# A change to a kernel

A Trainium2 kernel in Tile. Each change is traced through the code before it is run; then its result is given, and at the end why.

## The inputs

From the reference program:

~~~python
D_MODEL = 1024
BATCH = 1
SEQ = 256
DEPTH = 2
N_A_LAYERS = (DEPTH + 1) // 2
N_C_LAYERS = DEPTH // 2
D_FF = 4 * D_MODEL
EPS = 1e-6
NEG = -1e30
CONV_WIDTH = D_MODEL // 2
CONV_GROUPS = 8
CONV_K = 3
MLA_HEADS = 8
MLA_NOPE = 64
MLA_ROPE = 32
MLA_V = 64
MLA_KV_RANK = 256
MLA_Q_RANK = 3 * MLA_KV_RANK
ROPE_THETA = 10000.0
MLA_Q_BLOCK = 128
A_IN = 3 * CONV_WIDTH + MLA_Q_RANK + MLA_KV_RANK + MLA_ROPE
A_MIX = CONV_WIDTH + MLA_HEADS * MLA_V
NSA_HEADS = 16
NSA_GROUPS = 4
NSA_REP = NSA_HEADS // NSA_GROUPS
NSA_DH = 64
CMP_LEN = 32
CMP_STRIDE = 16
SLC_LEN = 64
N_SEL = 16
WINDOW = 512
NSA_Q_BLOCK = 32
FORCE_BONUS = 1e4
KV_W = NSA_GROUPS * NSA_DH
C_MIX = NSA_HEADS * NSA_DH
C_IN = C_MIX + 6 * KV_W + 3 * NSA_HEADS
kernel_name = "hybrid_shortconv_mla_nsa_trunk"
_drawn_inputs = setup_inputs
def setup_inputs(seed: int = 0) -> dict:
    key = jax.random.key(seed)
    ks = jax.random.split(key, 24)
    nA, nC, D = N_A_LAYERS, N_C_LAYERS, D_MODEL
    gain = lambda k, shape: 1.0 + _normal(k, shape, 0.05)
    return {
        "x": _normal(ks[0], (BATCH, SEQ, D), 1.0),
        "norm_mix_pre": gain(ks[1], (DEPTH, D)),
        "norm_mix_post": gain(ks[2], (DEPTH, D)),
        "norm_mlp_pre": gain(ks[3], (DEPTH, D)),
        "norm_mlp_post": gain(ks[4], (DEPTH, D)),
        "mlp_w1": _normal(ks[5], (DEPTH, D, D_FF), D ** -0.5),
        "mlp_w2": _normal(ks[6], (DEPTH, D_FF, D), D_FF ** -0.5),
        "a_w_in": _normal(ks[7], (nA, D, A_IN), D ** -0.5),
        "a_conv_w": _normal(ks[8], (nA, CONV_K, CONV_WIDTH), CONV_K ** -0.5),
        "a_q_norm": gain(ks[9], (nA, MLA_Q_RANK)),
        "a_w_q_up": _normal(ks[10], (nA, MLA_Q_RANK, MLA_HEADS * (MLA_NOPE + MLA_ROPE)), MLA_Q_RANK ** -0.5),
        "a_kv_norm": gain(ks[11], (nA, MLA_KV_RANK)),
        "a_w_kv_up": _normal(ks[12], (nA, MLA_KV_RANK, MLA_HEADS * (MLA_NOPE + MLA_V)), MLA_KV_RANK ** -0.5),
        "a_w_out": _normal(ks[13], (nA, A_MIX, D), A_MIX ** -0.5),
        "c_w_in": _normal(ks[14], (nC, D, C_IN), D ** -0.5),
        "c_cmp_pe_k": _normal(ks[15], (nC, CMP_LEN, NSA_DH), 0.1),
        "c_cmp_w1_k": _normal(ks[16], (nC, CMP_LEN, NSA_DH, NSA_DH), (CMP_LEN * NSA_DH) ** -0.5),
        "c_cmp_w2_k": _normal(ks[17], (nC, NSA_DH, NSA_DH), NSA_DH ** -0.5),
        "c_cmp_pe_v": _normal(ks[18], (nC, CMP_LEN, NSA_DH), 0.1),
        "c_cmp_w1_v": _normal(ks[19], (nC, CMP_LEN, NSA_DH, NSA_DH), (CMP_LEN * NSA_DH) ** -0.5),
        "c_cmp_w2_v": _normal(ks[20], (nC, NSA_DH, NSA_DH), NSA_DH ** -0.5),
        "c_w_out": _normal(ks[21], (nC, C_MIX, D), C_MIX ** -0.5),
    }
def setup_inputs(seed=0):
    import zlib
    import numpy as np
    out = dict(_drawn_inputs(seed))
    spreads = {}
    factors = {'a_q_norm': 7.798, 'a_kv_norm': 4.996, 'c_cmp_pe_k': 8.0}
    for name, (base, spread) in spreads.items():
        noise = np.random.default_rng([zlib.crc32(name.encode()), seed]).standard_normal(out[name].shape)
        drawn = base * np.exp(spread * noise) if base else spread * noise
        out[name] = __import__('jax').numpy.asarray(drawn.astype(out[name].dtype))
    for name, factor in factors.items():
        out[name] = (out[name] * factor).astype(out[name].dtype)
    return out
~~~

## The kernel

This version passes the check below. Parts that the changes do not touch are left out, as marked.

~~~python
import heapq
from contextlib import ExitStack
import numpy as np
import concourse.bass as bass
import concourse.tile as tile
from concourse import mybir
from concourse._compat import with_exitstack
F32 = mybir.dt.float32
F32R = mybir.dt.float32r
AF = mybir.ActivationFunctionType
OP = mybir.AluOpType
AX = mybir.AxisListType
PSUM = bass.MemoryType.PSUM
P = 128
S = 256
D = 1024
EPS = 1e-6
NEG = -1e30
BIG = 3e38
A_HEADS = 8
C_HEADS = 16
GRP = 4
REP = 4
DH = 64
# ... lines 25 to 30 stand in the diff
        self.cp = ctx.enter_context(tc.tile_pool(name="consts", bufs=1))
        self.mp = ctx.enter_context(tc.tile_pool(name="main", bufs=1))
        self.wp = ctx.enter_context(tc.tile_pool(name="weights", bufs=1))
        self.pa = ctx.enter_context(tc.tile_pool(name="acc", bufs=2, space=PSUM))
        self.pt = ctx.enter_context(tc.tile_pool(name="trp", bufs=2, space=PSUM))
        self.pool_no = 0
        self.tmp = []
        self.clk, self.pend, self.seq, self.busy = 0.0, [], 0, False
    def tick(self, ns):
        self.clk += ns
        if self.busy:
            return
        while self.pend and self.pend[0][0] <= self.clk:
            self.pop()
    def pop(self):
        _, _, fn = heapq.heappop(self.pend)
        was, self.busy = self.busy, True
        fn()
        self.busy = was
    def defer(self, ns, fn):
        heapq.heappush(self.pend, (self.clk + ns, self.seq, fn))
        self.seq += 1
    def rxof(self, rx, t):
        self.need(lambda: rx[t] is not None)
        return rx[t]
    def need(self, ready):
        while not ready():
            self.pop()
    def flush(self):
        while self.pend:
            self.pop()
    def mm(self, ps, a, b, start, stop, passes=1):
        self.nc.tensor.matmul(ps, a, b, start=start, stop=stop)
        n = 1
        for d in b.shape[1:]:
            n *= d
        self.tick(passes * max(25.0, n / 2.4 + 2.5))
    def tr(self, dst, src):
        self.nc.tensor.transpose(dst, src, self.ident)
        self.tick(109.0)
    def tr_r(self, dst, src):
        self.nc.tensor.transpose(dst.bitcast(F32R), src, self.ident_r)
        self.tick(56.0)
    def mm3(self, ps, x, w, start, stop):
        (xh, xl), (wh, wl) = x, w
        self.mm(ps, xh, wh, start, False)
        self.mm(ps, xh, wl, False, False)
        self.mm(ps, xl, wh, False, stop)
    def pool(self, name, **kw):
        self.pool_no += 1
        return self.tc.tile_pool(name=f"{name}{self.pool_no}", bufs=1, reuse_waits="tile", **kw)
    def small(self, w, tag, bufs=4):
        return self.mp.tile([P, w], F32, name=tag, tag=tag, bufs=bufs)
    def scratch(self, tag):
        return self.mp.tile([P, 512], F32, name=tag, tag=tag, bufs={"sq": 1, "pst": 2}[tag])
    def trp(self):
        return self.pt.tile([P, 4, P], F32, name="tr", tag="tr", bufs=2)
# ... lines 88 to 102 left out
    def chunk(self, ap, k, n, pool_hi=False, extra=False):
        nc = self.nc
        raw = self.wp.tile([P, 1024], F32, name="raw", tag="raw", bufs=4)[:, :k * n]
        nc.sync.dma_start(raw, ap)
        pool, tag, bufs = (self.xp, "x", XB) if extra else (self.wp, "w", WB)
        hi = pool.tile([P, 1024], F32R, name=tag + "hi", tag=tag + "hi", bufs=bufs)[:, :k * n]
        lo = pool.tile([P, 1024], F32R, name=tag + "lo", tag=tag + "lo", bufs=bufs)[:, :k * n]
        m = k * n // 2
        for i in range(2):
            sl = slice(i * m, (i + 1) * m)
            if pool_hi:
                nc.gpsimd.tensor_scalar(hi[:, sl], raw[:, sl], 1.0, 1.0, OP.mult, OP.mult)
            else:
                nc.scalar.activation(hi[:, sl], raw[:, sl], AF.Copy)
            nc.vector.tensor_tensor(lo[:, sl], raw[:, sl], hi[:, sl].bitcast(F32), op=OP.subtract)
        return hi.rearrange("p (k n) -> p k n", k=k), lo.rearrange("p (k n) -> p k n", k=k)
    def acc(self, i):
        return self.pa.tile([P, 512], F32, name=f"acc{i % 2}", tag=f"acc{i % 2}", bufs=2)
# ... lines 121 to 124 left out
    def kstep(self, ps, x, t, kt, w, i, first, last):
        self.mm3(ps, self.xslice(x, t, kt), (w[0][:, i, :], w[1][:, i, :]), first, last)
    def chunks(self, wname, j, cs, k, n, pool_hi=False, extra=0):
        return [self.chunk(self.A[wname][j, c], k, n, pool_hi, i < extra) for i, c in enumerate(cs)]
    def group(self, x, wname, j, nkt, n, epi, side, k=2, order=(0, 1), cs=None, major="t"):
        for _ in self.group_steps(x, wname, j, nkt, n, epi, side, k, order, cs, major):
            pass
    def group_steps(self, x, wname, j, nkt, n, epi, side, k=2, order=(0, 1), cs=None, major="t"):
        if cs is None:
            cs = self.chunks(wname, j, range(nkt // k), k, n)
        ps = {}
        if major == "t":
            seq = [(t, kt) for t in order for kt in range(nkt)]
        else:
            seq = [(t, c * k + i) for c in range(nkt // k) for t in order for i in range(k)]
        for t, kt in seq:
            if t not in ps:
                ps[t] = self.acc(side)[:, :n]
            self.kstep(ps[t], x, t, kt, cs[kt // k], kt % k, kt == 0, kt == nkt - 1)
            if kt == nkt - 1:
                epi(t, ps[t])
            yield
# ... lines 147 to 153 left out
        for hi, lo, src, gcol in parts:
            nc.scalar.activation(hi, src, AF.Copy, scale=gcol)
        for hi, lo, src, gcol in parts:
            nc.vector.scalar_tensor_tensor(lo, src, gcol, hi.bitcast(F32), OP.mult, OP.subtract)
    def transposed(self, src, gcols, res, q, new=None, n=4):
        new = new or self.xt_tile
        h, l = new("h"), new("l")
        ps = self.trp()
# ... lines 162 to 165 left out
    def xnorm(self, t):
        ms = self.small(2, "ms")
        for i in range(2):
            self.nc.scalar.activation(self.scratch("sq"), self.X[t][:, i * 512:(i + 1) * 512], AF.Square,
                                      scale=1.0 / 32.0, accum_out=ms[:, i:i + 1])
        return self.rstd_of((ms[:, 0:1], ms[:, 1:2]), EPS, "rx")
    def finish(self, t, ps, ms, cg, gp, idx, x, rx):
        nc = self.nc
        with self.tc.high_priority():
            sl = slice(cg * 512, (cg + 1) * 512)
# ... lines 176 to 182 left out
            for i in range(2):
                sl = slice(i * 512, (i + 1) * 512)
# ... lines 185 to 196 left out
    def gain_post(self, i):
        g = self.mp.tile([P, D], F32, name="gpost", tag="gpost", bufs=1)
        self.nc.sync.dma_start(g, self.A["gpost"][i:i + 1, :].to_broadcast([P, D]))
        return g
    def two_sided(self, x, wname, nkt, fin, k=2, tail=4, head=None, ahead=None):
        W = self.A[wname]
        ps = [[None, None], [None, None]]
        begun = set()
        if head is not None:
            ps[0], done = head
            begun |= {(0, 0), (0, 1)}
        else:
            done = 0
        def steps(c, cg, t, w):
            if ps[cg][t] is None:
                ps[cg][t] = self.acc(cg)
            for i in range(k):
                kt = c * k + i
                self.kstep(ps[cg][t], x, t, kt, w, i, (cg, t) not in begun, kt == nkt - 1)
                begun.add((cg, t))
        body = (nkt - tail) // k
        for c in range(body):
            for cg in range(2):
                if cg == 0 and c < done:
                    continue
                w = self.chunk(W[cg, c], k, 512)
                for t in range(2):
                    steps(c, cg, t, w)
        cs = [(c, cg, self.chunk(W[cg, c], k, 512)) for cg in range(2) for c in range(body, nkt // k)]
        if ahead is not None:
            ahead()
        for t in range(2):
            ms = self.small(2, "ms")
            for c, cg, w in cs:
                steps(c, cg, t, w)
                if c == nkt // k - 1:
                    fin(t, ps[cg][t], ms, cg)
    def w1_ahead(self, layer):
        self.open_extra()
        self.ahead = self.chunks(f"w1_{layer}", 0, range(4), 2, 512, extra=XB)
    def mlp(self, layer, x, rx, fin):
        nc, A = self.nc, self.A
# ... lines 239 to 267 left out
    def mixer_a(self, x, rx, fin):
        nc, A = self.nc, self.A
        with ExitStack() as st:
# ... lines 271 to 285 left out
            with self.pool("lc") as cpool:
# ... lines 287 to 321 left out
                qT = lp.tile([96, A_HEADS, S], F32, name="qT")
                kT = lp.tile([96, A_HEADS, S], F32, name="kT")
                ready = {}
                def heads_t(src, dst, j, t, name):
                    def fn():
                        pt = self.trp()
# ... lines 328 to 336 left out
                def epi_q(j):
                    def epi(t, ps):
                        q4 = qs[t][:, 4 * j:4 * j + 4, :]
                        p4 = ps.rearrange("p (h d) -> p h d", h=4)
                        qr = lp.tile([P, 128], F32, name="qr", tag="qr", bufs=2).rearrange("p (h d) -> p h d", h=4)
                        nc.scalar.activation(qr, p4[:, :, 64:96], AF.Copy, scale=rq[t])
                        nc.scalar.activation(q4[:, :, 0:64], p4[:, :, 0:64], AF.Copy, scale=rq[t])
                        self.rope(q4[:, :, 64:96], qr, rope_t[:, t], 4)
                        self.defer(3500.0, heads_t(qs, qT, j, t, "q"))
                    return epi
                def epi_k(t, ps):
                    nc.scalar.activation(ks[t][:, :, 0:64], ps.rearrange("p (h d) -> p h d", h=8), AF.Copy,
                                         scale=rkv[t])
                def epi_v(t, ps):
                    nc.vector.tensor_scalar(vs[t], ps.rearrange("p (h d) -> p h d", h=8), rkv[t], None, OP.mult)
                self.open_extra()
                cs = self.start(x)
# ... lines 354 to 367 left out
            mixT = [[None, None], [None, None]]
            mla = [[ap.tile([P, 4, P], F32R, name=f"ml{c}{t}") for c in "hl"] for t in range(2)]
            yps = [None]
            def head_qk(h):
                pr = []
                sc = pp.tile([P, 512], F32, name="sc", tag="sc", bufs=1)
                sps = [sc[:, 0:128], sc[:, 128:384]]
                for t in range(2):
                    self.need(lambda: ("q", h // 4, t) in ready and ("k", h // 4, t) in ready)
                    self.mm(sps[t], qT[:, h, t * P:(t + 1) * P], kT[:, h, :(t + 1) * P], True, True, 4)
                for t in range(2):
                    nk = (t + 1) * P
                    nm, sm, rs = self.small(1, "nm"), self.small(1, "sm"), self.small(1, "rs")
                    pb = ap.tile([P, nk], F32, name=f"pb{t}", tag=f"pb{t}", bufs=2)
                    nc.vector.tensor_tensor_reduce(pb, sps[t], mask[:, 256 - nk:], -1.0, BIG, OP.add, OP.min, nm)
                    nc.scalar.activation(pb, pb, AF.Exp, bias=nm, scale=-1.0, accum_out=sm)
                    nc.vector.reciprocal(rs, sm)
                    nc.gpsimd.tensor_scalar(pb, pb, rs, 1.0, OP.mult, OP.mult)
                    pr.append(pb)
                self.defer(3400.0, lambda: head_t(h, pr))
# ... lines 388 to 395 left out
            def head_pv(h, psb):
                if h % 2 == 0:
                    yps[0] = pp.tile([P, 512], F32, name="yp", tag="yp", bufs=1)[:, :256]
# ... lines 399 to 413 left out
            def epi_hv(t, ps):
                u = ap.tile([P, 512], F32, name="cu", tag="cu", bufs=2)
                nc.vector.scalar_tensor_tensor(u, ps, self.rxof(rx, t), gcs[t], OP.mult, OP.mult)
                def later():
                    pt = self.trp()
# ... lines 419 to 423 left out
            def epi_gb(t, ps):
# ... lines 425 to 433 left out
                def later():
                    pt = self.trp()
# ... lines 436 to 441 left out
                    nc.vector.tensor_tensor(ml, cv, mh.bitcast(F32), op=OP.subtract)
                    mixT[t][1] = (mh, ml)
                self.defer(1500.0, later)
            self.group(x, "a_in", 3, 8, 512, epi_gb, 1)
            gp = self.gain_post(0)
            self.two_sided(mixT, "a_out", 8, lambda *a: fin(*a, gp), ahead=lambda: self.w1_ahead(0))
    def rope(self, dst, src, tab, h):
# ... lines 449 to 452 left out
        x1, x2 = src[:, :, 0:16], src[:, :, 16:32]
        nc.gpsimd.tensor_tensor(a[:, :, 0:16], x2, sin, op=OP.mult)
        nc.gpsimd.tensor_tensor(a[:, :, 16:32], x1, sin, op=OP.mult)
        nc.vector.tensor_tensor(dst[:, :, 0:16], x1, cos, op=OP.mult)
        nc.vector.tensor_tensor(dst[:, :, 16:32], x2, cos, op=OP.mult)
        nc.vector.tensor_tensor(dst[:, :, 0:16], dst[:, :, 0:16], a[:, :, 0:16], op=OP.subtract)
        nc.vector.tensor_tensor(dst[:, :, 16:32], dst[:, :, 16:32], a[:, :, 16:32], op=OP.add)
    def compress_blocks(self, pool, pp, z, tok, t):
        nc = self.nc
        pt = self.trp()
        for g in range(GRP):
            self.tr(pt[:, g, :], tok[:, g, :])
        nc.scalar.activation(z[0:64, 0:4, t * P:(t + 1) * P], pt[0:64], AF.Copy)
        lo = max(t * P - 1, 0)
        nc.vector.tensor_copy(z[64:128, 0:4, lo:(t + 1) * P - 1], pt[64:128, :, 1 - t:])
    def compress(self, pool, pp, z, w1, name, hout):
        nc = self.nc
        ph = pp.tile([P, 512], F32, name="sc", tag="sc", bufs=2)
        for i in range(16):
            self.mm(ph[0:64, 0:75], w1[:, i, :], z[:, :, 2 * i:2 * i + 225:16], i == 0, i == 15, 4)
        b = pool.tile([64, 1], F32, name=name + "b")
        nc.vector.tensor_copy(b, ph[0:64, 60:61])
        xx = pool.tile([64, 60], F32, name=name + "x")
        nc.vector.tensor_scalar(xx, ph[0:64, 0:60], b, None, OP.add)
        y = pool.tile([64, 60], F32, name=name + "y")
        nc.vector.tensor_tensor(y, xx, xx, op=OP.mult)
        nc.vector.tensor_scalar(y, y, 0.044715, 1.0, OP.mult, OP.add)
        nc.vector.tensor_tensor(y, y, xx, op=OP.mult)
        nc.scalar.activation(y, y, AF.Exp, scale=-2.0 * 0.7978845608028654)
        nc.vector.tensor_scalar(y, y, 1.0, None, OP.add)
        nc.vector.reciprocal(y, y)
        hout(xx.rearrange("p (g n) -> p g n", g=GRP), y.rearrange("p (g n) -> p g n", g=GRP))
    def mixer_c(self, x, rx, fin):
        nc, A = self.nc, self.A
        with ExitStack() as st:
            lp = st.enter_context(self.pool("ca"))
            pp = st.enter_context(self.pool("caps", space=PSUM))
            cbias = lp.tile([P, 2, C_HEADS, 16], F32, name="cbias")
            has = lp.tile([P, 2], F32, name="has")
            kTh = lp.tile([P, GRP, 2, 2, P], F32R, name="kTh")
            kTl = lp.tile([P, GRP, 2, 2, P], F32R, name="kTl")
            vh = [lp.tile([P, 4, 256], F32R, name=f"vh{t}") for t in range(2)]
            vl = [lp.tile([P, 4, 256], F32R, name=f"vl{t}") for t in range(2)]
            for v in vh + vl:
                nc.gpsimd.memset(v[:, :, 64:192].bitcast(F32), 0.0)
            kc = lp.tile([P, GRP, 2, 16], F32R, name="kc")
# ... lines 499 to 505 stand in the diff
            def rq_of(t):
                if rq[t] is None:
                    rq[t] = self.mp.tile([P, 1], F32, name=f"rq8{t}")
                    nc.vector.tensor_scalar(rq[t], self.rxof(rx, t), 0.125, None, OP.mult)
                return rq[t]
            with self.pool("cmp") as kp:
                tok = [kp.tile([P, 8, P], F32, name=f"tok{t}") for t in range(2)]
                w1 = [kp.tile([P, 16, 64], F32, name="cw1_" + n) for n in "kv"]
                z = [kp.tile([P, 5, S], F32, name="z_" + n) for n in "kv"]
                w2k = kp.tile([64, P], F32, name="w2k")
                w2v = kp.tile([64, 64], F32, name="w2v")
                hk = kp.tile([64, GRP, NCMP], F32, name="hk")
                hv = kp.tile([64, GRP, 3, 16], F32, name="hv")
                nc.gpsimd.memset(hv, 0.0)
                left = [0]
                def epi_c(t, ps):
                    src = ps.rearrange("p (b d) -> p b d", b=8)[:, :, None, :].to_broadcast([P, 8, 2, 64])
                    nc.scalar.activation(tok[t].rearrange("p b (c d) -> p b c d", c=2), src, AF.Copy, scale=self.rxof(rx, t))
                    for i in range(2):
                        def fn(i=i):
                            self.compress_blocks(kp, pp, z[i], tok[t][:, 4 * i:4 * i + 4, :], t)
# ... lines 527 to 529 left out
                def fold(i):
                    if i == 0:
                        self.compress(kp, pp, z[0], w1[0], "ck", out_k)
                        self.defer(3500.0, last_k)
                    else:
                        self.compress(kp, pp, z[1], w1[1], "cv", out_v)
                        self.defer(3500.0, last_v)
                def out_k(xx, y):
                    nc.vector.tensor_tensor(hk, xx, y, op=OP.mult)
                def out_v(xx, y):
                    for c in range(3):
                        nc.vector.tensor_tensor(hv[:, :, c, 0:NCMP], xx, y, op=OP.mult)
                def last_k():
                    ph = pp.tile([P, 512], F32, name="sc", tag="sc", bufs=2)
                    self.mm(ph[:, 0:60], w2k, hk.rearrange("p g n -> p (g n)"), True, True, 4)
                    pk = ph[:, 0:60].rearrange("p (g n) -> p g n", g=GRP)
                    nc.scalar.activation(kc[:, :, 0, 0:NCMP], pk, AF.Copy)
                    nc.vector.tensor_tensor(kc[:, :, 1, 0:NCMP], pk, kc[:, :, 0, 0:NCMP].bitcast(F32),
                                            op=OP.subtract)
                    left[0] += 1
                def last_v():
                    ph = pp.tile([P, 512], F32, name="sc", tag="sc", bufs=2)
                    for g in range(GRP):
                        self.mm(ph[0:48, g * 64:(g + 1) * 64], hv[:, g].rearrange("p c n -> p (c n)"), w2v,
                                True, True, 4)
                    for par in range(2):
                        dst = vcs.rearrange("p (a b) d -> p a b d", b=2)[:, :, par, 64 * par:64 * par + 64]
                        src = ph[0:48, 0:256].rearrange("p (a b d) -> p a b d", a=2, b=2)[:, :, par, :]
                        nc.scalar.activation(dst, src, AF.Copy)
                        nc.vector.tensor_tensor(dst[32:48], src[32:48], dst[32:48].bitcast(F32), op=OP.subtract)
                    left[0] += 1
                def epi_k(t, ps):
                    p8 = ps.rearrange("p (b d) -> p b d", b=8)
                    h = kp.tile([P, 8, 2, 64], F32R, name="kdh", tag="kdh", bufs=1)
                    l = kp.tile([P, 8, 2, 64], F32R, name="kdl", tag="kdl", bufs=1)
                    nc.scalar.activation(h, p8[:, :, None, :].to_broadcast([P, 8, 2, 64]), AF.Copy, scale=self.rxof(rx, t))
                    for c in range(2):
                        nc.vector.scalar_tensor_tensor(l[:, :, c, :], p8, self.rxof(rx, t), h[:, :, c, :].bitcast(F32),
                                                       OP.mult, OP.subtract)
                    def later(src, dst, br):
                        pt = self.trp()
                        for g in range(GRP):
                            self.tr_r(pt[:, g, :], src[:, br * 4 + g].rearrange("p c d -> p (c d)"))
                        if br == 0:
                            nc.scalar.activation(dst[:, :, br, t, :], pt, AF.Copy)
                        else:
                            nc.vector.tensor_copy(dst[:, :, br, t, :], pt)
                        left[0] += 1
                    for i, (src, dst) in enumerate(((h, kTh), (l, kTl))):
                        for br in range(2):
                            self.defer(2200.0 + 1200.0 * i + 600.0 * br,
                                       lambda src=src, dst=dst, br=br: later(src, dst, br))
                def epi_v(br):
                    def epi(t, ps):
                        p4 = ps[:, 0:256].rearrange("p (a b d) -> p a b d", a=2, b=2)
                        h4 = vh[t][:, 2 * br:2 * br + 2].rearrange("p a (c d) -> p a c d", c=4)
                        l4 = vl[t][:, 2 * br:2 * br + 2].rearrange("p a (c d) -> p a c d", c=4)
                        nc.scalar.activation(h4[:, :, 0:4:3, :], p4, AF.Copy, scale=self.rxof(rx, t))
                        for b in range(2):
                            nc.vector.scalar_tensor_tensor(l4[:, :, 3 * b, :], p4[:, :, b, :], self.rxof(rx, t),
                                                           h4[:, :, 3 * b, :].bitcast(F32), OP.mult, OP.subtract)
                        if br == 0:
                            epi_g(t, ps[:, 256:304])
                    return epi
                def epi_g(t, ps):
                    e = kp.tile([P, 48], F32, name="ge", tag="ge", bufs=1)
                    nc.scalar.activation(e, ps, AF.Copy, scale=self.rxof(rx, t))
                    nc.scalar.activation(e, e, AF.Exp, scale=-1.0)
                    nc.vector.tensor_scalar(e, e, 1.0, None, OP.add)
                    g2 = gates[t].rearrange("p a b -> p (a b)")
                    nc.vector.reciprocal(g2, e)
                    nc.vector.tensor_scalar(g2[:, 0:16], g2[:, 0:16], has[:, t:t + 1], None, OP.mult)
                cs = self.ahead
                for i, n in enumerate("kv"):
                    nc.sync.dma_start(w1[i], A["cw1_" + n])
                    nc.sync.dma_start(z[i][:, 4, :], A["pe_" + n])
                nc.sync.dma_start(w2k, A["w2k"])
                nc.sync.dma_start(w2v, A["w2v"])
                nc.sync.dma_start(has, A["has"])
                nc.sync.dma_start(cbias, A["cbias"])
                self.group(x, "c_in", 0, 8, 512, epi_c, 0, cs=cs)
# ... lines 611 to 617 stand in the diff
            def epi_q(j):
                def epi(t, ps):
                    q8 = qp.tile([P, 8, P], F32R, name="q8", tag="q8", bufs=1)
                    p8 = ps.rearrange("p (h d) -> p h d", h=8)
                    r = rq_of(t)
                    nc.scalar.activation(q8[:, :, 0:64], p8, AF.Copy, scale=r)
                    nc.vector.scalar_tensor_tensor(q8[:, :, 64:128], p8, r, q8[:, :, 0:64].bitcast(F32),
                                                   OP.mult, OP.subtract)
                    def later(i):
# ... lines 627 to 678 stand in the diff
                                                   OP.add, OP.min, nm[:, br:br + 1])
# ... lines 680 to 694 stand in the diff
                for b in range(n):
                    self.tr(pt[:, b, :], pb[:, b * P:(b + 1) * P])
                nc.scalar.activation(ph[:, :, r, :], pt[:, 0:n, :], AF.Copy)
                nc.vector.tensor_tensor(pl[:, :, r, :], pt[:, 0:n, :], ph[:, :, r, :].bitcast(F32), op=OP.subtract)
            def unit_pv(gp, g, t):
                par, nb = g % 2, t + 1
                ph, pl = pts[g, t]
                mms = []
                for b in range(2 * nb):
                    br, kb = b // nb, b % nb
                    vs = slice(par * P, (par + 1) * P)
                    sh, sl = vh[kb][:, br * 2 + gp, vs], vl[kb][:, br * 2 + gp, vs]
                    mh, ml = [q[:, b].rearrange("p a b -> p (a b)") for q in (ph, pl)]
                    mms += [(sh, mh), (sl, mh), (sh, ml)]
                mms.append((vcs[:, g, :], ("ptc", g, t)))
                for i, (a, b) in enumerate(mms):
                    pvq.append((gp, g, t, a, b, par == 0 and i == 0, par == 1 and i == len(mms) - 1))
            def pv(n):
                for _ in range(min(n, len(pvq))):
                    gp, g, t, a, b, first, last = pvq.pop(0)
                    if first:
                        yps[gp, t] = self.acc(1)
                    if isinstance(b, tuple):
                        b = ptc[g, t]
                    self.mm(yps[gp, t], a, b, first, last)
                    if last:
                        mh, ml = self.xt_tile("h"), self.xt_tile("l")
                        m2 = mh.rearrange("p a b -> p (a b)")
                        y = yps[gp, t]
                        nc.scalar.activation(m2, y, AF.Copy)
# ... lines 725 to 774 stand in the diff
        nc.vector.tensor_reduce(m, s3, AX.X, OP.max)
        nc.vector.tensor_tensor(s3, s3, m[:, :, None].to_broadcast([P, 8, 16]), op=OP.subtract)
        nc.scalar.activation(s3, s3, AF.Exp)
        z = self.small(8, "csm")
        nc.vector.tensor_reduce(z, s3, AX.X, OP.add)
# ... lines 780 to 793 stand in the diff
    def start(self, x):
        nc, A = self.nc, self.A
        W = A["a_in"]
        cs = []
        with self.pool("init") as ip:
            raws = [ip.tile([P, 8, P], F32, name=f"x0{t}") for t in range(2)]
            def part(t, q):
                nc.sync.dma_start(raws[t][:, 4 * q:4 * q + 4, :], A["xT"][t, :, 4 * q:4 * q + 4, :])
                h, l = self.xt_tile("h"), self.xt_tile("l")
                self.split_scaled_([(h[:, i, :], l[:, i, :], raws[t][:, 4 * q + i, :],
                                    self.cols[:, 4 * q + i:4 * q + i + 1]) for i in range(4)])
                x[t][q] = (h, l)
            part(0, 0)
            cs.append(self.chunk(W[0, 0], 2, 512, pool_hi=True))
            part(1, 0)
            cs.append(self.chunk(W[0, 1], 2, 512, pool_hi=True))
            part(0, 1)
            part(1, 1)
            cs.append(self.chunk(W[0, 2], 2, 512, extra=True))
            cs.append(self.chunk(W[0, 3], 2, 512))
        for t in range(2):
            nc.sync.dma_start(self.X[t], A["x"][t * P:(t + 1) * P, :])
            self.rx0[t] = self.xnorm(t)
        nc.sync.dma_start(self.ident, A["ident"])
        nc.scalar.activation(self.ident_r, self.ident, AF.Copy)
        return cs
    def run(self):
        nc, A = self.nc, self.A
# ... lines 822 to 826 left out
        nc.scalar.activation(self.small(1, "warm"), self.mhalf, AF.Exp)
        nc.sync.dma_start(self.cols, A["cols"])
        self.X = [self.mp.tile([P, D], F32, name=f"X{t}") for t in range(2)]
        x, rx = [[None, None], [None, None]], [None, None]
        self.rx0 = rx
        with self.tc.manual_schedule(engines={mybir.EngineType.PE}):
            for layer in range(2):
                for part in range(2):
                    idx = 2 * layer + part + 1
                    nx, nrx = [[None, None], [None, None]], [None, None]
                    def fin(t, ps, ms, cg, gp, idx=idx, nx=nx, nrx=nrx):
                        self.finish(t, ps, ms, cg, gp, idx, nx, nrx)
                    if part == 1:
                        self.mlp(layer, x, rx, fin)
                    elif layer == 0:
# ... lines 842 to 844 left out
                    x, rx = nx, nrx
# ... lines 846 to 854 left out
def _pack(i):
# ... lines 856 to 883 left out
    order = [kvs[:, j] for j in (0, 1, 2, 4)]
# ... lines 885 to 902 left out
    live = ki <= qi
# ... lines 904 to 906 left out
    bias = np.where(live[:, None, :], -(slopes[None, :, None] * dist[:, None, :]), f(NEG)).astype(f)
# ... lines 908 to 919 left out
def kernel(**inputs):
# ... lines 921 to 924 left out
    A, arrays = {}, {}
    for k, v in packed.items():
        arrays["in_" + k] = v
        A[k] = nc.dram_tensor("in_" + k, v.shape, mybir.dt.from_np(v.dtype), kind="ExternalInput").ap()
# ... lines 929 to 933 left out
~~~

## The check

Each version is built for the chip and then run in the instruction-level simulator with its race detector on. The run must end, and the outputs must be finite and agree with the reference within bounds. A version can fail by a data race, a semaphore race, a deadlock, NaN or inf, wrong values, a read of memory that it has not written, or a refusal by the build. The simulator fills memory that was never written with NaN and refuses most reads of bytes that still belong to an earlier tile. Tile gives a tile its slot at its first write; tiles of one tag take their slots in the order in which the code first writes them, while other ready work may be reordered; a deadlock over slots is found when the kernel is built.

## Change 1, to the kernel above

~~~diff
--- before.py
+++ after.py
@@ -25,6 +25,10 @@
 NCMP = 15
 WB = 5
 XB = 3
+LAG = 5
+PBN = 6
+PVN = (4, 4, 4, 4, 6, 8)
+FILL = (650.0, 650.0, 650.0, 650.0, 650.0, 650.0, 650.0, 650.0, 1300.0, 1300.0, 1300.0, 1300.0)
 class Trunk:
     def __init__(self, ctx, tc, A, out):
         self.tc, self.nc, self.A, self.out = tc, tc.nc, A, out
@@ -499,7 +503,7 @@
             nc.gpsimd.memset(kc.bitcast(F32), 0.0)
             vcs = lp.tile([48, GRP, P], F32R, name="vcs")
             nc.gpsimd.memset(vcs.bitcast(F32), 0.0)
-            qT = [[lp.tile([P, 4, P], F32R, name=f"qT{t}{j}") for j in range(4)] for t in range(2)]
+            qT = [[None] * 4 for t in range(2)]
             gates = [lp.tile([P, 3, C_HEADS], F32, name=f"gates{t}") for t in range(2)]
             rq = [None, None]
             q1cs = []
@@ -611,7 +615,6 @@
                 self.close_extra()
                 self.group(x, "c_in", 1, 8, 512, epi_k, 1)
                 self.group(x, "c_v0", 0, 8, 304, epi_v(0), 0)
-                self.group(x, "c_v1", 0, 8, 256, epi_v(1), 1, k=4)
                 self.need(lambda: left[0] == 10)
             qp = st.enter_context(self.pool("cq"))
             got = set()
@@ -627,52 +630,87 @@
                         pt = self.trp()
                         for r in range(4):
                             self.tr_r(pt[:, r, :], q8[:, 4 * i + r, :])
+                        qT[t][2 * j + i] = lp.tile([P, 4, P], F32R, name="qT", tag="qT", bufs=6)
                         nc.scalar.activation(qT[t][2 * j + i], pt, AF.Copy)
                         got.add((2 * j + i, t))
                     for i in range(2):
                         self.defer(1800.0 + 600.0 * i, lambda i=i: later(i))
                 return epi
             self.group(x, "c_in", 2, 8, 512, epi_q(0), 0, order=(1, 0))
-            q1 = self.group_steps(x, "c_in", 3, 8, 512, epi_q(1), 0, order=(1, 0))
             mixT = [[None, None], [None, None]]
-            out_ps = {}
-            def out_steps():
-                cs = self.chunks("c_out", 0, range(2), 2, 512, True)
-                for t in (1, 0):
-                    out_ps[t] = self.acc(0)
-                    for kt in range(4):
-                        self.kstep(out_ps[t], mixT, t, kt, cs[kt // 2], kt % 2, kt == 0, False)
+            ready, out_ps, out_cs = {}, {}, {}
+            gp_ = self.gain_post(2)
+            vcs_ = self.chunks("c_v1", 0, range(2), 4, 256)
+            qcs = []
+            def out_steps(cg, t, cs):
+                if (cg, t) not in out_ps:
+                    out_ps[cg, t] = (self.acc(cg) if (cg, t) != (1, 0) else
+                                     pp.tile([P, 512], F32, name="sc", tag="sc", bufs=2))
+                for c in cs:
+                    if (cg, c) not in out_cs:
+                        out_cs[cg, c] = self.chunk(A["c_out"][cg, c], 2, 512)
+                    for i in range(2):
+                        self.kstep(out_ps[cg, t], mixT, t, 2 * c + i, out_cs[cg, c], i, 2 * c + i == 0, 2 * c + i == 7)
                         yield
-            fills = [q1, out_steps()]
+                if cs[-1] == 3:
+                    if cg == 0:
+                        out_ms[t] = self.small(2, "ms")
+                    fin(t, out_ps[cg, t], out_ms[t], cg, gp_)
+            out_ms = {}
+            def q1_steps(t):
+                if not qcs:
+                    qcs.extend(self.chunks("c_in", 3, range(4), 2, 512))
+                yield from self.group_steps(x, "c_in", 3, 8, 512, epi_q(1), 0, order=(t,), cs=qcs)
+            def mixed(t, gp):
+                return lambda: (t, gp) in ready and self.clk >= ready[t, gp]
+            def always():
+                return True
+            fills = [("vw", always, self.group_steps(x, "c_v1", 0, 8, 256, epi_v(1), 0, k=4, order=(1, 0), cs=vcs_)),
+                     ("q1", always, q1_steps(1)),
+                     ("q0", always, q1_steps(0)),
+                     ("a1", mixed(1, 0), out_steps(0, 1, (0, 1))),
+                     ("a0", mixed(0, 0), out_steps(0, 0, (0, 1))),
+                     ("b1", always, out_steps(1, 1, (0, 1))),
+                     ("c1", mixed(1, 1), out_steps(0, 1, (2, 3))),
+                     ("b0", always, out_steps(1, 0, (0, 1))),
+                     ("d1", always, out_steps(1, 1, (2, 3))),
+                     ("c0", mixed(0, 1), out_steps(0, 0, (2, 3))),
+                     ("d0", always, out_steps(1, 0, (2, 3)))]
             credit = [0.0]
-            def fill(which, ns):
-                if fills[which] is None:
-                    return
+            def step():
+                try:
+                    next(fills[0][2])
+                except StopIteration:
+                    fills.pop(0)
+            def fill(ns):
                 credit[0] += ns
                 while credit[0] > 0:
-                    try:
-                        next(fills[which])
-                    except StopIteration:
-                        fills[which] = None
+                    if not fills or not fills[0][1]():
+                        credit[0] = 0.0
                         return
-                    credit[0] -= 650.0
-            heads = [(gp, g, t, r) for gp in range(2) for g in (2 * gp, 2 * gp + 1) for t in (1, 0)
+                    was = self.clk
+                    step()
+                    credit[0] -= self.clk - was
+            def force(name):
+                while any(n == name for n, _, _ in fills):
+                    step()
+            heads = [(gp, g, t, r) for gp in range(2) for t in (1, 0) for g in (2 * gp, 2 * gp + 1)
                      for r in range(REP)]
             ptc, yps, biases, pts, pvq, waiting = {}, {}, {}, {}, [], []
             def head_qk(gp, g, t, r):
                 self.need(lambda: (g, t) in got)
-                if (g, "b") not in biases:
-                    b = biases[g, "b"] = qp.tile([P, REP, 256], F32, name="bias", tag="bias", bufs=2)
+                if g not in biases:
+                    b = biases[g] = qp.tile([P, REP, 256], F32, name="bias", tag="bias", bufs=2)
                     nc.sync.dma_start(b, A["bias"][:, g])
-                bias = biases[g, "b"]
+                bias = biases[g]
                 h, nk = 4 * g + r, (t + 1) * P
                 nb = t + 1
                 sp = pp.tile([P, 512], F32, name="sc", tag="sc", bufs=2)[:, :2 * nk]
                 for i, k in enumerate((kTh, kTl)):
                     self.mm(sp, qT[t][g][:, r, :], k[:, g, :, 0:nb, :].rearrange("p a b c -> p a (b c)"),
                             i == 0, i == 1)
-                pb = qp.tile([P, 2 * nk], F32, name=f"pbn{t}", tag=f"pbn{t}", bufs=4)
-                nm, sm, cf = self.small(2, "nm2"), self.small(2, "sm2"), self.small(2, "cf2")
+                pb = qp.tile([P, 512], F32, name="pbn", tag="pbn", bufs=PBN)[:, :2 * nk]
+                nm, sm = self.small(2, "nm2"), self.small(2, "sm2")
                 for br in range(2):
                     sl = slice(br * nk, (br + 1) * nk)
                     nc.vector.tensor_tensor_reduce(pb[:, sl], sp[:, sl], bias[:, r, 256 - nk:], -1.0, BIG,
@@ -680,15 +718,15 @@
                     nc.scalar.activation(pb[:, sl], pb[:, sl], AF.Exp, bias=nm[:, br:br + 1], scale=-1.0,
                                          accum_out=sm[:, br:br + 1])
                 nc.vector.reciprocal(sm, sm)
-                nc.vector.tensor_tensor(cf, gates[t][:, 1:3, h], sm, op=OP.mult)
                 for br in range(2):
                     sl = slice(br * nk, (br + 1) * nk)
-                    nc.gpsimd.tensor_scalar(pb[:, sl], pb[:, sl], cf[:, br:br + 1], 1.0, OP.mult, OP.mult)
+                    nc.gpsimd.tensor_scalar(pb[:, sl], pb[:, sl], sm[:, br:br + 1], gates[t][:, 1 + br, h:h + 1],
+                                            OP.mult, OP.mult)
                 return pb
             def head_t(gp, g, t, r, pb):
                 n = 2 * (t + 1)
                 if r == 0:
-                    pts[g, t] = [qp.tile([P, n, 4, P], F32R, name=f"pt{c}{t}", tag=f"pt{c}{t}", bufs=1)
+                    pts[g, t] = [qp.tile([P, 4, 4, P], F32R, name=f"pt{c}", tag=f"pt{c}", bufs=2)[:, 0:n]
                                  for c in "hl"]
                 ph, pl = pts[g, t]
                 pt = self.trp()
@@ -725,50 +763,41 @@
                         nc.vector.tensor_tensor(ml.rearrange("p a b -> p (a b)"), y, m2.bitcast(F32),
                                                 op=OP.subtract)
                         mixT[t][gp] = (mh, ml)
-            LAG = 5
-            seq = heads + [None] * (LAG + 4)
-            prob, late, fns = {}, [], []
-            for i, hd in enumerate(seq):
-                if hd is not None:
-                    gp, g, t, r = hd
-                    if g % 2 == 0 and t == 1 and r == 0:
+                        ready[t, gp] = self.clk + 1500.0
+            late, prob, fns = [], {}, []
+            for i in range(len(heads) + LAG + 8):
+                if i < len(heads):
+                    gp, g, t, r = heads[i]
+                    if i % 8 == 0:
                         if gp == 1:
-                            while fills[0] is not None:
-                                fill(0, 650.0)
-                            credit[0] = 0.0
-                        for tt in (1, 0):
-                            self.need(lambda: (2 * gp, tt) in got and (2 * gp + 1, tt) in got)
-                            fns += self.cmp_scores(qp, pp, qT[tt], kc, cbias[:, tt], gates[tt], gp, tt, ptc)
-                    prob[i] = head_qk(*hd)
-                pv(4 if hd is not None else 8)
-                if i < 16:
-                    fill(0, 900.0 if i < 12 else 0.0)
-                elif i >= 24:
-                    fill(1, 450.0)
+                            force(f"q{t}")
+                        self.need(lambda: (2 * gp, t) in got and (2 * gp + 1, t) in got)
+                        fns = self.cmp_scores(qp, pp, qT[t], kc, cbias[:, t], gates[t], gp, t, ptc)
+                    prob[i] = head_qk(*heads[i])
+                if late and i >= LAG + 3:
+                    force("vw")
+                pv(PVN[i // 8])
+                fill(FILL[i // 4])
                 while late:
                     unit_pv(*late.pop())
-                if fns and i in (5, 6, 7, 8, 23, 24, 25, 26):
+                if i < len(heads) and i % 8 in (5, 6):
                     fns.pop(0)()
                 j = i - LAG
                 if 0 <= j < len(heads):
                     head_t(*heads[j], prob.pop(j))
                     if heads[j][3] == REP - 1:
                         late.append(heads[j][:3])
-            while late:
-                unit_pv(*late.pop())
             pv(len(pvq))
-            while fills[1] is not None:
-                fill(1, 650.0)
-        gp_ = self.gain_post(2)
-        self.two_sided(mixT, "c_out", 8, lambda *a: fin(*a, gp_),
-                       head=([out_ps[0], out_ps[1]], 2), ahead=lambda: self.w1_ahead(1))
+            while fills:
+                step()
+        self.w1_ahead(1)
     def cmp_scores(self, qp, pp, qT, kc, cbias, gates, gp, t, ptc):
         nc = self.nc
         sp = pp.tile([P, 512], F32, name="sc", tag="sc", bufs=2)
         for h in range(8):
             g, r = 2 * gp + h // 4, h % 4
             self.mm(sp[:, h * 32:(h + 1) * 32], qT[g][:, r, :], kc[:, g].rearrange("p c n -> p (c n)"), True, True, 4)
-        s3 = qp.tile([P, 8, 16], F32, name="cs3", tag="cs3", bufs=2)
+        s3 = qp.tile([P, 8, 16], F32, name="cs3", tag="cs3", bufs=1)
         nc.vector.tensor_reduce(s3, sp[:, 0:256].rearrange("p (h c n) -> p h n c", h=8, c=2), AX.X, OP.add)
         nc.vector.tensor_tensor(s3, s3, cbias[:, 8 * gp:8 * gp + 8, :], op=OP.add)
         m = self.small(8, "cmx")
@@ -780,14 +809,14 @@
         nc.vector.reciprocal(z, z)
         nc.vector.tensor_tensor(z, z, gates[:, 0, 8 * gp:8 * gp + 8], op=OP.mult)
         nc.vector.tensor_tensor(s3, s3, z[:, :, None].to_broadcast([P, 8, 16]), op=OP.mult)
-        pc = qp.tile([P, 8, 3, 16], F32R, name="cpc", tag="cpc", bufs=2)
+        pc = qp.tile([P, 8, 3, 16], F32R, name="cpc", tag="cpc", bufs=1)
         nc.scalar.activation(pc[:, :, 0:3:2, :], s3[:, :, None, :].to_broadcast([P, 8, 2, 16]), AF.Copy)
         nc.vector.tensor_tensor(pc[:, :, 1, :], s3, pc[:, :, 0, :].bitcast(F32), op=OP.subtract)
         def later(i):
             pt = self.trp()
             for r in range(4):
                 self.tr_r(pt[0:48, r, :], pc[:, 4 * i + r].rearrange("p c n -> p (c n)"))
-            o = qp.tile([48, 512], F32R, name="ptc", tag="ptc", bufs=4)
+            o = qp.tile([48, 512], F32R, name="ptc", tag="ptc", bufs=3)
             nc.scalar.activation(o.rearrange("p (a b) -> p a b", a=4), pt[0:48], AF.Copy)
             ptc[2 * gp + i, t] = o
         return [lambda i=i: later(i) for i in range(2)]
~~~

### Trace

1. The hunks in order.
 - Constants: `LAG`, `PBN`, `PVN` (6 entries), `FILL` (12 entries).
 - `qT`: eight fixed tiles become tag `qT`, `bufs=6`, in `lp`.
 - The `c_v1` group leaves the `cmp` scope.
 - `later(i)` makes the `qT` tile.
 - `fills` becomes one list vw, q1, q0, a1, a0, b1, c1, b0, d1, c0, d0, using `acc(0)`, `acc(1)` and one `sc` tile.
 - Head order becomes gp, t, g, r.
 - `pbn` is one tag with 6 slots; `cf` goes, and the GpSimd operation takes two pointer scalars.
 - `pth`/`ptl` are full size, `bufs=2`.
 - The main loop is rewritten and `two_sided` is replaced by the fills.
 - `cs3` 2 to 1, `cpc` 2 to 1, `ptc` 4 to 3.

2. Space. `qT`: 16384 to 12288, -4096. `pbn`: 4·1024+4·2048 = 12288 against 6·2048 = 12288, 0. `pt`: 2·(4096+8192) = 24576 against 4·8192 = 32768, +8192. `cs3` -512, `cpc` -1536, `ptc` -2048. The sum is 0 bytes, before dropping `cf2`. PSUM stays at acc 4 + tr 2 + sc 2 = 8 banks.

3. Does the seventh `qT` tile wait on readers later in PE order? First writes are (t1,g0),(t1,g1),(t0,g0),(t0,g1), then (t1,g2),(t1,g3) from q1, then (t0,g2),(t0,g3) from q0. vw costs 16·3·109 ≈ 5240 ns, and q1 and q0 about 5180 each. Credit is 650 per trip, so vw ends near i=8, q1 near 16, q0 near 24. The seventh and eighth tiles need (t1,g0),(t1,g1), whose last readers are the heads at i=0..7. These lie well before q0 ends. `force(f"q{t}")` at i=16 and i=24, followed by `need(... in got)`, guards the readers of the new tiles.

4. `vh`/`vl` branch 1: who writes before pv reads? Unit 0 is appended to `late` at i=8. At i=9 `if late and i >= LAG + 3: force("vw")` runs before `unit_pv`, and its first matmul is at i=10. `epi_v(1)` touches only `vh`, `vl` and `rx`; `epi_g`, which needs `kp`, runs for br 0 inside the old scope. `left[0] == 10` counts 8 `later` calls plus `last_k` and `last_v`, so moving `c_v1` leaves it reachable.

5. `pbn`: head i+5 first writes before `head_t` reads head i, so i..i+5 are live, six tiles for six slots. Head i+6 comes after `head_t(i)`.

6. `pth`/`ptl` with two slots: unit k is first written at i=4k+5 and queued at 4k+9. Unit 0 (13 matmuls) runs 4,4,4,1 at i=10..13, and unit 2 first writes in `head_t` at i=13, after pv. Unit 1 runs i=14..17, unit 3 writes at 17. Unit 2 (7) runs 18,19, unit 4 writes at 21. Unit 3 runs 22,23, unit 5 writes at 25. Unit 4 runs 26..29, unit 6 writes at 29. Unit 5 runs 4,4,5 at 30..32, unit 7 writes at 33. Every old unit is finished in PE order before its slot is wanted.

7. `ptc` with three slots: writes at i=5,6,13,14,21,22,29,30. The fourth (i=14) needs (g0,t1), last read at i=13. The fifth needs (g1,t1), read at 17. The eighth (i=30) needs (g2,t1), read in pv at i=29. `ptc[g, t]` exists before each lookup. `cpc` is read at i%8 = 5 and 6 and rewritten at the next multiple of 8.

8. Can the long-held `sc` tile of b0 starve `head_qk`? b0 follows c1, which needs `ready[1, 1]`, set when unit 5 ends at i=32, plus 1500 ns. The last head is i=31 and the last `cmp_scores` is i=24. No later user of `sc` remains.

9. acc slots. acc1 sequence: yps(0,1), yps(0,0), yps(1,1) at i=26, then b1 near i=32, yps(1,0) at i=34. b1 holds one and yps tiles use the other in turn; a round-robin or free choice gives the same. acc0: vw two, q1, q0, then a1 and a0 hold both, and nothing else asks until `mlp`. Each of these acc groups has its own bank while it is open, so the `first_mm` clearing of a bank that the Trainium skill's PSUM page describes cannot hit another of them.

10. Weights, five slots. vcs 2, released before `qcs` 4. Then (0,0),(0,1); (1,0),(1,1); at c1 live are (1,0),(1,1),(0,2),(0,3); b0 frees (1,0),(1,1) before d1 takes two. Peak 4.

11. `mixT` against `x`: the slot count of `xt_tile` is not printed. `mixT[1][0]` is made at i=17, after q1 was forced, so both `x[1]` pairs are dead; `mixT[0][0]` at i=23 takes the second; `mixT[1][1]` at 32 follows q0. Live pairs never exceed four there. If slots rotate and it waits for `x[0]`, q0's matmuls (done by i=24) need none of the held tiles, and yps(1,1) begins only at i=26.

12. Values. c1/d1 and c0/d0 call `fin` as (t,0),(t,1), sharing `out_ms[t]`, as `two_sided` did per t. The start flag falls on 2c+i=0 and the stop on 7. Each fill reads a `mixT` that a `mixed` gate or an earlier entry guarantees; the closing `while fills` runs after `pv(len(pvq))`. `pb*sm*gate` equals `pb*(gate*sm)` up to rounding; both scalars are [P,1] fp32 in SBUF. Where GpSimd's rule for two pointers is concerned, the Trainium skill does not say; the pair shares one dtype.

13. Indices: i reaches 44; 44//8=5 and 44//4=11 lie in range. `gpost` is loaded earlier, after all `fin` calls of the previous part. The hidden body of `finish` now sees t=1 before t=0; `rxof` waits by `need`, while the body of `xslice` is not printed.

14. Weighing: no certain fault was met. The riskiest access is the reuse of `pth`/`ptl` with two slots, closed by `pv(PVN[i // 8])` draining each unit before `head_t` writes the unit two later. The remaining doubt lies in the unprinted `xt_tile` and `finish`. The forecast is a pass.

Verdict before the run: it passes the check (chance of passing: 80 in 100).

### Result

The version passed the check.

## Why change 1 passed

A near version deadlocked:

~~~text
DeadlockException: Deadlock detected!
Tile gpost_5199 (needed by I-5200, InstDMACopy from kernel.py::203) is waiting for a slot of tag 'gpost' (without tag= or offset=, a tile's tag is its name) of pool 'main' (bufs=1); all of that tag's slots are held by gpost_3845.
Tile whi_5034 (needed by I-5036, InstActivation from kernel.py::120) is waiting for a slot of tag 'whi' (without tag= or offset=, a tile's tag is its name) of pool 'weights' (bufs=5); all of that tag's slots are held by whi_4924, whi_4943, whi_4971, whi_4991, whi_5015.
[cut]
~~~

From that version to this one (the hunks that bear on the fault; 9 others are left out):

~~~diff
--- before.py
+++ after.py
@@ -638,5 +645,6 @@
             def out_steps(cg, t, cs):
                 if (cg, t) not in out_ps:
-                    out_ps[cg, t] = self.acc(cg)
+                    out_ps[cg, t] = (self.acc(cg) if (cg, t) != (1, 0) else
+                                     pp.tile([P, 512], F32, name="sc", tag="sc", bufs=2))
                 for c in cs:
                     if (cg, c) not in out_cs:
@@ -665,7 +673,7 @@
                      ("b1", always, out_steps(1, 1, (0, 1))),
                      ("c1", mixed(1, 1), out_steps(0, 1, (2, 3))),
+                     ("b0", always, out_steps(1, 0, (0, 1))),
                      ("d1", always, out_steps(1, 1, (2, 3))),
-                     ("b0", mixed(0, 1), out_steps(1, 0, (0, 1))),
-                     ("c0", always, out_steps(0, 0, (2, 3))),
+                     ("c0", mixed(0, 1), out_steps(0, 0, (2, 3))),
                      ("d0", always, out_steps(1, 0, (2, 3)))]
             credit = [0.0]
~~~

The place where the near version failed is the weights pool, tag `whi`, with `WB = 5` slots, during the output projection. Each `c_out` chunk is kept in `out_cs` and read for both t. In the near version the PE order was b1, c1, d1, b0, c0. When d1 started, (1,0) and (1,1) still waited for b0, and (0,2) and (0,3) for c0. d1 then asked for (1,2) and (1,3), making six chunks for five slots. The message shows `whi_5034` waiting with five `whi` tiles held. It is likely (1,3), whose holders could be released only by PE work queued behind d1. `gpost_5199` waits on `gpost_3845`, likely the next part's gain waiting for this part's `fin` calls, so a consequence.

Here `("b0", always, out_steps(1, 0, (0, 1)))` stands before d1. It frees (1,0) and (1,1), so the `c_out` chunks peak at four.

The early b0 would be a third claimant of the two `acc1` slots, beside b1's open sum and `yps(1,0)`. The line choosing `pp.tile([P, 512], F32, name="sc", tag="sc", bufs=2)` for (1, 0) avoids that. b0 follows c1, whose gate opens only after unit 5 ends at i=32, past the last `head_qk` at 31. That tiles hold their slots until their last reader comes from the message and the code's order.

On a chip. No chip run of this version is shown, and a pass in the simulator leaves that open.

The trace in hindsight. The forecast was right. Step 10 decided it: "b0 frees (1,0),(1,1) before d1 takes two. Peak 4" recounts correctly, and is exactly what the near version lacked. Steps 8 and 9 close the `sc` and `acc1` side, though neither says that b0 in `acc(1)` would be a third claimant.

Recounted: space sum 0 bytes, eight PSUM banks, units of 13 and 7 matmuls, i up to 44. Step 14 ranks `pth`/`ptl` as the riskiest reuse; the near run shows that the `whi` slots were a real edge.

Step 11 rested on the unprinted slots of `xt_tile`, and step 13 on the unprinted `finish` and `xslice`. The pass settles these for the simulator, as well as the two-pointer GpSimd operand that step 12 left open.

To carry over. When projection steps for two row tiles share cached weight chunks, list in PE order each chunk's first and last reader, and count the live ones against the tag's slots. If a step is moved earlier to free chunks, recount the accumulator slots it then holds.
